# A change to a kernel

A Trainium2 kernel in raw Bass. Each change is traced through the code before it is run; then its result is given, and at the end why.

## The inputs

From the reference program:

~~~python
D_MODEL = 1024
BATCH = 1
SEQ = 512
DEPTH = 2
D_MIX = D_MODEL
HEAD_DIM = 64
D_SC = D_MIX // 4
D_ATT = D_MIX // 2
D_CC = D_MIX // 4
N_Q_HEADS = D_ATT // HEAD_DIM
N_KV_HEADS = 2
GQA_GROUP = N_Q_HEADS // N_KV_HEADS
SC_WIDTH = 3
CC_WIDTH = 31
WINDOW = 128
BLOCK = 128
ROPE_THETA = 10000.0
D_FF = 2816
LN_EPS = 1e-5
ALPHA = (2.0 * DEPTH) ** 0.25
BETA = (8.0 * DEPTH) ** -0.25
IN_SIZES = (D_SC, D_SC, D_SC, N_Q_HEADS * HEAD_DIM, N_KV_HEADS * HEAD_DIM, N_KV_HEADS * HEAD_DIM, D_CC, D_CC)
D_IN = sum(IN_SIZES)
IN_OFFSETS = tuple(int(v) for v in np.cumsum(IN_SIZES)[:-1])
MEM_LEN = 256
EPS = 1e-6
MIX_WIDTH = D_MODEL
ML_HEADS = 4
ML_WIDTH = MIX_WIDTH // 2
ML_HD = ML_WIDTH // ML_HEADS
ML_CHUNK = 64
RG_WIDTH = MIX_WIDTH - ML_WIDTH
RG_BLOCKS = 4
RG_BW = RG_WIDTH // RG_BLOCKS
RG_CONV = 4
RG_C = 8.0
IN_COLS = 4 * ML_WIDTH + 2 * ML_HEADS + 2 * RG_WIDTH
SW_HEADS = 16
SW_KV_HEADS = 4
SW_HD = D_MODEL // SW_HEADS
SW_GROUP = SW_HEADS // SW_KV_HEADS
def setup_inputs(seed=0):
    out = dict(first_inputs(seed))
    for name, value in second_inputs(seed + 1).items():
        if name != "x":
            out[name + "_2"] = value
    return out
def setup_inputs(seed=0):
    import zlib
    import numpy as np
    out = dict(_drawn_inputs(seed))
    spreads = {}
    factors = {'attn_sink': 8.0,
     'ev_conv_b_2': 2.675,
     'ev_rg_ba_2': 34.715,
     'ev_rg_bx_2': 8.0,
     'od_sinks_2': 2.948,
     'g_mix_post_2': 3.426,
     'g_x_pre_2': 4.019,
     'g_x_post_2': 9.208,
     'g_ff_pre_2': 14.373,
     'g_ff_post_2': 15.449}
    for name, (base, spread) in spreads.items():
        noise = np.random.default_rng([zlib.crc32(name.encode()), seed]).standard_normal(out[name].shape)
        drawn = base * np.exp(spread * noise) if base else spread * noise
        out[name] = __import__('jax').numpy.asarray(drawn.astype(out[name].dtype))
    for name, factor in factors.items():
        out[name] = (out[name] * factor).astype(out[name].dtype)
    return out
~~~

## The kernel

This version passes the check below. Parts that the changes do not touch are left out, as marked.

~~~python
import math
from contextlib import ExitStack
import numpy as np
import concourse.bass as bass
from concourse import mybir
F32 = mybir.dt.float32
F32R = mybir.dt.float32r
I32 = mybir.dt.int32
ALU = mybir.AluOpType
ACT = mybir.ActivationFunctionType
AX = mybir.AxisListType.X
P = 128
T = 512
D = 1024
KD = 8
NB = 4
# ... lines 17 to 22 left out
RAW = 3
SPL = 4
# ... lines 25 to 47 left out
             ("ev_rg_ba_2", 4), ("ev_rg_bx_2", 4), ("ev_rg_lambda_2", 4)]
V_OFF = {}
V_W = 0
for _n, _s in VEC_SIZES:
    V_OFF[_n] = V_W
# ... lines 53 to 58 stand in the diff
    if isinstance(keys, str):
        yield keys
    else:
        for k in keys:
            yield from flat(k)
class Ring:
    def __init__(self, items):
        self.q = [(i, ()) for i in items]
    def take(self):
        return self.q.pop(0)
    def give(self, item, *keys):
        self.q.append((item, keys))
class Counts:
# ... lines 72 to 75 left out
    def tag(self, sem, key):
        self.n[sem] += 1
        self.found[key] = (sem, self.n[sem])
        return 1
    def tag_dma(self, sem, key):
        self.n[sem] += 16
        self.found[key] = (sem, self.n[sem])
        return 16
    def at(self, key):
        if self.known is None:
            return None, 0
        sem, n = self.known[key]
        return self.sems[sem], n
    def own(self, sem):
        return self.sems[sem], self.n[sem]
class Once:
    def __init__(self, eng):
        self.eng, self.seen = eng, {}
    def wait_ge(self, sem, n):
        if n and self.seen.get(id(sem), 0) < n:
            self.eng.wait_ge(sem, n)
            self.seen[id(sem)] = n
class Tiles:
    def __init__(self, nc, es):
        def sb(name, shape, dt=F32):
            return es.enter_context(nc.sbuf_tensor(name, shape, dt))
# ... lines 102 to 111 left out
        self.M0 = sb("M0", [P, KD, T])
        self.M1 = sb("M1", [P, KD, T])
        self.raw = [sb(f"raw{i}", [P, KD, P]) for i in range(RAW)]
# ... lines 115 to 138 left out
class Stats:
# ... lines 140 to 142 left out
        self.s2, self.f2 = walk.tmp.take()
        if mean:
            self.s1, self.f1 = walk.tmp.take()
    def add(self, ap, key, eng="dve"):
# ... lines 147 to 160 left out
        ap, key, q, a = self.tail
# ... lines 162 to 180 left out
        ap, key, q, a = self.tail or (None,) * 4
# ... lines 182 to 206 left out
class Walk:
    def __init__(self, tiles, d, units_in):
# ... lines 209 to 212 left out
        self.psum = Ring(tiles.banks)
# ... lines 214 to 219 left out
        self.xs = [None] * KD
# ... lines 221 to 223 left out
        self.hid_free = [()] * 16
# ... lines 225 to 228 left out
        self.hs = [None] * KD
# ... lines 230 to 235 left out
    def uid(self, name):
        self.n_uid += 1
        return f"{name}#{self.n_uid}"
    def nothing(self, *a, **kw):
        pass
    load_unit = split_unit = load_x = load_constants = wait_constants = load_small = store = nothing
    p_first = p_last = p_split = p_square = p_sum_dve = p_sum_pool = nothing
    p_column_sums = rstd = p_broadcast = p_copy_act = p_copy_dve = p_mul = nothing
    p_center_add = p_center_sum = p_center_sub = nothing
    p_bn_scale = p_bn_affine = p_bn_lo = p_scaled_hi = p_scaled_lo = p_post_scale = p_post_add = nothing
    p_silu = p_gated = p_squared = p_residual = p_to_y = nothing
    p_rope = p_turn4 = p_score = p_exps = p_norm = p_turn = p_value = nothing
    p_tap = p_sigmoid = p_cc_norm = p_silu_ln = nothing
# ... lines 249 to 255 stand in the diff
        i = self.u
        self.u += 1
        if self.units_in is None:
            self.units.append((*w, k0, nk, c0))
            return i
# ... lines 261 to 285 left out
    def project_group(self, cols, xs, k0=0, order=None):
        nk = len(xs)
# ... lines 288 to 290 left out
        for w, c0 in cols:
            u = self.next_unit(w, c0, k0, nk, base)
            us.append((u, *self.psum.take()))
        for n_k, k in enumerate(order or range(nk)):
            if xs[k] is None:
                self.drain()
            h, l, lo = xs[k][:3]
            hi = xs[k][-1]
# ... lines 299 to 302 left out
    def project(self, w, c0, xs, k0=0):
        return self.project_group([(w, c0)], xs, k0)[0]
    def stream(self, cols, xs):
        todo = list(cols)
        got = []
        def start(order=None):
            got.extend(self.project_group(todo[:LEAD], xs, 0, order))
        def nxt():
            if not got:
                got.extend(self.project_group(todo[:1], xs))
            todo.pop(0)
            return got.pop(0)
        nxt.start = start
        return nxt
    def split(self, hi, lo, src, *after):
        k = self.uid("split")
        self.p_split(k, hi, lo, src, after)
        return k
# ... lines 321 to 324 left out
    def sum_dve(self, out, a, b, after):
        k = self.uid("sum")
        self.p_sum_dve(k, out, a, b, after)
        return k
    def sum_pool(self, out, a, b, after):
        k = self.uid("sum")
        self.p_sum_pool(k, out, a, b, after)
        return k
    def column_sums(self, tb, nt, at, i, blocks, x, after):
        k = self.uid("colsum")
        self.p_column_sums(k, tb, nt, at, i, blocks, x, after)
        return k
    def broadcast(self, bank, blocks, c, o, after):
        k = self.uid("bcast")
        self.p_broadcast(k, bank, blocks, c, o, after)
        return k
    def copy_act(self, out, in_, *after):
        k = self.uid("copy")
        self.p_copy_act(k, out, in_, after)
        return k
    def copy_dve(self, out, in_, *after):
        k = self.uid("copy")
        self.p_copy_dve(k, out, in_, after)
        return k
# ... lines 349 to 354 stand in the diff
            self.tmp.give(a, *keys)
    def reclaim(self, aps):
        ids = [id(a) for a in aps]
        got = [keys for a, keys in self.tmp.q if id(a) in ids]
        assert len(got) == len(aps)
        self.tmp.q = [x for x in self.tmp.q if id(x[0]) not in ids]
        return got
    def m_enter(self):
        return [self.hid_free[s] for s in range(KD, 16)] + [self.m_last]
    def m_leave(self, *keys):
        for s in range(KD, 16):
            self.hid_free[s] = keys
# ... lines 367 to 370 left out
    def center(self):
        XR = self.t.XR
        s, f = self.tmp.take()
        k = self.uid("center")
# ... lines 375 to 380 left out
        bank, bf = self.psum.take()
# ... lines 382 to 388 left out
    def block_norm(self, l, which, nxt=None):
# ... lines 390 to 416 left out
    def scaled_split(self, m, name, l):
# ... lines 418 to 420 left out
        def lo():
# ... lines 422 to 448 left out
    def ffn(self, w_up, w_down, nf, gated, take, extra=None):
# ... lines 450 to 456 left out
        nxt = self.stream(cols, self.xs)
# ... lines 458 to 464 left out
        def up(c):
            nonlocal rr_used
            for j in chunks[c]:
                s = (c % 2) * KD + j % KD
                hi, lo = self.hid[s]
                h, f2 = self.tmp.take()
                q, f1 = self.tmp.take()
# ... lines 472 to 497 left out
        def down(c):
            src = [self.hid[(c % 2) * KD + j % KD] + (ready[j],) for j in chunks[c]]
# ... lines 500 to 533 left out
    def rope(self, bank, key, scale, outs, *free):
        a_, f1 = self.tmp.take()
        b_, f2 = self.tmp.take()
        k = self.uid("rope")
        self.p_rope(k, bank, scale, outs, a_, b_, key, f1, f2, free)
        self.psum.give(bank, f"{k}.a")
        keys = [f"{k}.{i}" for i in range(len(outs))]
        self.tmp.give(a_, keys)
        self.tmp.give(b_, keys)
        return keys
    def value_rows(self, bank, key, out, rr, *free):
# ... lines 545 to 550 left out
        def rest():
            vb, vf = self.psum.take()
            k = self.uid("turn4")
            self.p_turn4(k, vb, q, (a, vf))
            self.tmp.give(q, k)
            v = self.copy_dve(out, vb[:, :].rearrange("p (b c) -> p b c", b=NB), k, *free)
            self.psum.give(vb, v)
            return v
        return rest
    def attention(self, heads, H, blocks, mask, sink, outs, done, on_act=False):
        S, C, PT, obank = {}, {}, {}, {}
# ... lines 562 to 568 stand in the diff
            bank, f = self.psum.take()
            s, sf = self.tmp.take()
            self.p_score(f"{a}.{h}.{b}", bank, s, C[h][0], b, nk * P, q[:, b * P:(b + 1) * P],
                         k[:, k0 * P:(k0 + nk) * P], mask[:, c0:c0 + nk * P], (f, qk), (sf, C[h][1]))
            self.psum.give(bank, f"{a}.{h}.{b}.max")
# ... lines 574 to 580 stand in the diff
            if b == NB - 1:
                self.sm_ring.give(C[h][0], [f"{a}.{h}.{i}.norm" for i in range(NB)])
        def turn(h, b):
            w = blocks(b)[1] * P
            s = S.pop((h, b))
            bank, f = self.psum.take()
            pt, pf = self.tmp.take()
            k = f"{a}.{h}.{b}"
            self.p_turn(k, bank, s, pt, w, f, pf)
            self.tmp.give(s, f"{k}.turn")
# ... lines 591 to 608 stand in the diff
                yield
            for lag, f in ((NORM, norm), (VALUE, value), (0, score), (TURN, turn)):
                if 0 <= n - lag < H * NB:
                    f(*divmod(n - lag, NB))
            if n < H * NB and n % NB == NB - 1:
# ... lines 614 to 624 stand in the diff
        nxt = self.stream([(w, m * P) for m in range(KD)], self.hs)
        nxt.start(order)
        self.drain()
        if finish:
            finish()
# ... lines 630 to 632 left out
        for s in range(KD):
            self.hid_free[s] = t
    def conv(self, acc, src, taps, pad, bias, key, *free):
# ... lines 636 to 638 left out
        for j in order:
            s = j - pad
            lo, hi = max(0, -s), min(T, T - s)
            k = self.uid("tap")
            self.p_tap(k, acc[:, lo:hi], src[:, lo + s:hi + s], f(j), bias, last is None,
                       (key, free) if last is None else last)
            last = k
            yield last
    def mixer1(self, l):
        t = self.t
        Y, M0, M1, vec, hid = t.Y, t.M0, t.M1, t.vec, self.hid
        self.hs[:] = [None] * KD
# ... lines 651 to 657 stand in the diff
        self.lend(extra[4:], menter)
# ... lines 659 to 677 stand in the diff
            q, f = self.tmp.take()
            k = self.uid("gate")
            self.p_sigmoid(k, q, gb, (gt, f))
            self.psum.give(gb, k)
            ab, at = nxt()
# ... lines 683 to 685 left out
            gens.append(self.conv(Y[:, 2 + i, :], Y[:, i, :],
# ... lines 687 to 768 left out
    def mixer2(self):
        t = self.t
        Y, M0, M1, hid, sm, VT = t.Y, t.M0, t.M1, self.hid, t.sm, t.VT
        self.hs[:] = [None] * KD
        w = ("ev_w_in_2", 0)
        menter = self.m_enter()
# ... lines 775 to 778 left out
        nxt = self.stream([(w, c) for c in cols], self.xs)
# ... lines 780 to 788 left out
        FP, f1 = self.tmp.take()
        E_, f2 = self.tmp.take()
# ... lines 791 to 871 left out
        for h in range(4):
            if h == 3:
                menter = [menter, self.reclaim(third)]
# ... lines 875 to 879 left out
            tq = self.mul(M0[:, h, :], qb[:, :], rr[:, :], qt, menter, rrt)
# ... lines 881 to 885 left out
            kb, kt = nxt()
# ... lines 887 to 911 left out
        def weights_of(h, s):
            tq, tk, tv, to = qkvo[h]
# ... lines 914 to 985 left out
    def rope_tables(self, after):
        k = self.uid("table")
        pi_, f = self.tmp.take()
        self.load_small("pos", f"{k}.pos", pi_[:, :].bitcast(I32), self.d["pos"], f)
        an, f1 = self.tmp.take()
        k_, f2 = self.tmp.take()
        for i in range(15):
            self.p_table(k, i, pi_, an, k_, (f"{k}.pos", f1, f2), after)
# ... lines 994 to 997 left out
        self.table_keys = (f"{k}.14", f"{k}.cos")
    def swa(self):
        t = self.t
        Y, M0, M1 = t.Y, t.M0, t.M1
        self.hs[:] = [None] * KD
# ... lines 1003 to 1009 stand in the diff
            pass
        self.p_scale_tables(rr, (self.table_keys, rrt))
        extra = [Y[:, i, :] for i in range(4, 8)] + [M1[:, i, :] for i in (6, 7)]
        self.lend(extra[:4], yf)
        self.lend(extra[4:], menter)
        mem = Memory(self, 1, Y[:, 0:4, :], yf)
# ... lines 1016 to 1024 stand in the diff
        def query(i):
# ... lines 1026 to 1038 stand in the diff
        query(0)
        self.fill_with(self.attention(heads, 16, lambda b: (max(b - 1, 0), 2 - (b == 0), P if b == 0 else 0), t.M2m,
                                      lambda h: t.CT[:, C_SINK + 16 + h:C_SINK + 17 + h], self.to_hidden(0), done),
                       EVERY2, DELAY2)
        key(1)
        vts.append(v_rest())
# ... lines 1045 to 1048 left out
        vts.append(v_rest())
        self.tmp.give(rr, vts[1])
# ... lines 1051 to 1065 left out
    def memory_rms(self):
        raw = self.t.Y[:, 0:4, :]
# ... lines 1068 to 1081 left out
    def cross(self, l, mem):
        t = self.t
        Y, M0, M1, hid = t.Y, t.M0, t.M1, self.hid
        KT = M1[:, 0:4, :].rearrange("p a (b t) -> p (a b) t", b=2)
        VR = M1[:, 4:8, :].rearrange("p (m a) t -> p m (a t)", m=2)
        kt = [mem.moved[m // 2] for m in range(KD)]
        vt = mem.moved[KD - 1]
        self.hs[:] = [None] * KD
        menter = self.m_enter()
        tq = []
        nxt = self.stream([(("w_xq_2", l), m * P) for m in range(KD)], self.xs)
# ... lines 1093 to 1096 left out
        S, C = {}, {}
# ... lines 1098 to 1122 left out
        def value(h):
            o = 4 * (h % 2)
            for j in range(2):
# ... lines 1126 to 1130 left out
                hi, lo = hid[s]
# ... lines 1132 to 1200 left out
class Memory:
    def __init__(self, walk, l, raw, *free):
        self.w, self.l, self.at = walk, l, ("w_xkv_2", l)
# ... lines 1204 to 1207 left out
        self.ms, self.kt, self.vt, self.pend = [], [], [], None
# ... lines 1209 to 1236 left out
        bank, key = w.project(self.at, D + m * P, self.ms)
# ... lines 1238 to 1243 left out
    def turn(self):
# ... lines 1245 to 1249 left out
        bank, free = w.psum.take()
        k = f"{self.k}.turn{m}"
        w.p_mem_turn(k, bank, q, (c, free))
        w.tmp.give(q, k)
        out = w.t.XM[:, 4:8, :].rearrange("p (m a) t -> p m (a t)", m=2)[:, :, m * P:(m + 1) * P]
        self.vt.append(w.copy_act(out, bank[:, 0:256].rearrange("p (b c) -> p b c", b=2), k, w.x_free, self.raw_done))
        w.psum.give(bank, self.vt[-1])
    def move(self):
        w = self.w
        self.turn()
        menter = w.m_enter()
        self.moved = []
        for a in range(KD):
            keys = self.kt[2 * a:2 * a + 2] if a < 4 else self.vt
            k = f"{self.k}.move{a}"
            w.p_move(k, w.t.M1[:, a, :], w.t.XM[:, a, :], (keys, menter))
            self.moved.append(k)
        w.x_used([self.last, self.moved[-1]])
class Engine(Walk):
    def __init__(self, eng, counts, tiles, d, units_in):
        super().__init__(tiles, d, units_in)
        self.e, self.hold = eng, Once(eng)
        self.at, self.tag, self.tag_dma, self.own = counts.at, counts.tag, counts.tag_dma, counts.own
        self.s = counts.sems
class Sync(Engine):
# ... lines 1275 to 1284 stand in the diff
    def load_constants(self):
        self.e.dma_start(self.t.CT[:, :], self.d["consts"]).then_inc(self.s["ct"], self.tag_dma("ct", "ct.c"))
        self.e.dma_start(self.t.VT[:, :], self.d["vecs"]).then_inc(self.s["ct"], self.tag_dma("ct", "ct"))
    def load_small(self, sem, key, out, src, after):
        for f in flat(after):
            self.hold.wait_ge(*self.at(f))
        self.e.dma_start(out, src).then_inc(self.s[sem], self.tag_dma(sem, key))
    def store(self, m, key):
# ... lines 1293 to 1295 left out
        if m == KD - 1:
            self.hold.wait_ge(*self.own("out"))
class Tensor(Engine):
    def wait_constants(self):
        self.hold.wait_ge(*self.at("ct"))
    def p_first(self, us, k, n, first, h, hi):
        e, hold, at, t = self.e, self.hold, self.at, self.t
        for u, bank, free in us:
            if first:
                hold.wait_ge(*at(f"lo.{u}"))
                for f in flat(free):
# ... lines 1307 to 1312 left out
        e, hold, at, t = self.e, self.hold, self.at, self.t
        for f in flat(lo):
            hold.wait_ge(*at(f))
        for u, bank, free in us:
# ... lines 1317 to 1354 left out
    def p_value(self, key, out, vs, pt, after):
        self.hold.wait_ge(*self.at(f"{key}.pt"))
        for f in flat(after):
            self.hold.wait_ge(*self.at(f))
        for i, v in enumerate(vs):
            m = self.e.matmul(out, v, pt[:, i * P:(i + 1) * P], start=i == 0, stop=i == len(vs) - 1)
        m.then_inc(self.s["pe"], self.tag("pe", f"{key}.value"))
# ... lines 1362 to 1376 left out
        for o, src, ready in ((0, G, f"{kk}.a"), (16, L_, f"{kk}.e")):
# ... lines 1378 to 1397 left out
    def p_weights(self, k, h, s, mb, sbk, ex, pe_after, dve_after, col):
        M0, t0 = self.t.M0, s * P
        for f in flat(pe_after):
            self.hold.wait_ge(*self.at(f))
        self.e.matmul(sbk[:, 0:T - t0], M0[:, 4 + h, t0:t0 + P], M0[:, h, t0:T], start=True, stop=True).then_inc(
# ... lines 1403 to 1448 left out
class Scalar(Engine):
    def wait_constants(self):
        self.hold.wait_ge(*self.at("ct"))
    def split_unit(self, i):
        nk, r, s = self.units_in[i][3], i % RAW, i % SPL
        self.hold.wait_ge(*self.at(f"raw.{i}"))
        if i >= SPL:
            self.hold.wait_ge(*self.at(f"mm.{i - SPL}"))
        self.e.activation(self.t.wh[s][:, 0:nk, :], self.t.raw[r][:, 0:nk, :], ACT.Copy).then_inc(
            self.s["hi"], self.tag("hi", f"hi.{i}"))
    def p_split(self, k, hi, lo, src, after):
        for f in flat(after):
            self.hold.wait_ge(*self.at(f))
        self.e.activation(hi, src, ACT.Copy).then_inc(self.s["act"], self.tag("act", f"{k}.hi"))
# ... lines 1463 to 1470 left out
    def rstd(self, k, c, tb, nt, blocks, n, e, mean, after):
# ... lines 1472 to 1476 left out
        else:
            self.e.activation(c[:, 0:w], c[:, 24:24 + w], ACT.Sqrt, bias=self.t.eps(e), scale=1.0 / n).then_inc(
                self.s["act"], self.tag("act", f"{k}.sd"))
    def p_bn_affine(self, k, m, q, g, b, halves, x_free):
        e, hold, at, t = self.e, self.hold, self.at, self.t
        hold.wait_ge(*at(f"{k}.q"))
        if halves:
            for f in flat(x_free):
                hold.wait_ge(*at(f))
            e.activation(t.XH[:, m, :], q[:, :], ACT.Identity, bias=b, scale=g).then_inc(
                self.s["act"], self.tag("act", f"{k}.h"))
        e.activation(t.XR[:, m, :], q[:, :], ACT.Identity, bias=b, scale=g).then_inc(
            self.s["act"], self.tag("act", f"{k}.x"))
    def p_scaled_hi(self, k, m, g, after):
        for f in flat(after):
            self.hold.wait_ge(*self.at(f))
        self.e.activation(self.t.XH[:, m, :], self.t.XR[:, m, :], ACT.Copy, scale=g).then_inc(
# ... lines 1494 to 1503 left out
    def p_rope(self, k, bank, scale, outs, a_, b_, key, f1, f2, free):
        self.hold.wait_ge(*self.at(key))
        for f in flat(f2):
            self.hold.wait_ge(*self.at(f))
        for q in range(4):
            o, i = 32 * q, 32 * (q ^ 1)
            sw = self.e.activation(b_[o:o + 32, :], bank[i:i + 32, :], ACT.Copy)
        sw.then_inc(self.s["act"], self.tag("act", f"{k}.sw"))
    def p_exps(self, k, c, tiles, sink, last):
        self.hold.wait_ge(*self.at(f"{k}.m"))
        self.e.activation(c[:, 12:16], c[:, 4:8], ACT.Exp, bias=sink)
        for b, s in enumerate(tiles):
            x = self.e.activation(s, s, ACT.Exp, bias=c[:, 4 + b:5 + b], accum_out=c[:, 8 + b:9 + b])
        x.then_inc(self.s["act"], self.tag("act", f"{k}.exp"))
    def p_norm(self, k, b, c, s, on_act):
        if on_act:
            self.hold.wait_ge(*self.at(f"{k}.rs"))
            self.e.activation(s, s, ACT.Copy, scale=c[:, 20 + b:21 + b]).then_inc(
                self.s["act"], self.tag("act", f"{k}.{b}.norm"))
    def p_turn(self, key, bank, s, pt, w, free, pf):
# ... lines 1524 to 1526 left out
        self.e.activation(pt[:, 0:w], bank[:, 0:w], ACT.Copy).then_inc(self.s["act"], self.tag("act", f"{key}.pt"))
# ... lines 1528 to 1531 left out
    def p_silu_ln(self, k, q, ap, g, b, after):
        for f in flat(after):
            self.hold.wait_ge(*self.at(f))
        self.e.activation(q[:, :], ap, ACT.Silu, bias=b, scale=g).then_inc(self.s["act"], self.tag("act", k))
    def p_gate_columns(self, kk, G, W_, cb, z, zz, after, wf, zf):
        v = W_[:, 32:48]
        self.hold.wait_ge(*self.at(f"{kk}.abs"))
        self.e.activation(v, v, ACT.Exp, scale=-1.0).then_inc(self.s["act"], self.tag("act", f"{kk}.exp"))
    def p_gate_rows(self, kk, G, W_, FP, E_, L_, cb, free):
        self.hold.wait_ge(*self.at(f"{kk}.l"))
        self.e.activation(L_[0:4, :], L_[0:4, :], ACT.Exp, scale=-1.0).then_inc(
            self.s["act"], self.tag("act", f"{kk}.e"))
    def p_lambda(self, k, s1, z, zz, after):
        self.hold.wait_ge(*self.at(f"{k}.abs"))
        self.e.activation(s1[:, 0:4], s1[:, 0:4], ACT.Exp, scale=-1.0).then_inc(
# ... lines 1547 to 1559 left out
    def p_lru_3(self, k, r_, th, free):
# ... lines 1561 to 1564 left out
        self.hold.wait_ge(*self.own("act"))
        self.e.activation(r_[:, :], r_[:, :], ACT.Exp, scale=-1.0).then_inc(self.s["act"], self.tag("act", f"{k}.ex"))
# ... lines 1567 to 1584 left out
    def p_table(self, k, i, pi_, an, k_, start, after):
# ... lines 1586 to 1592 left out
    def p_mem_hi(self, k, hi, src, after):
        for f in flat(after):
            self.hold.wait_ge(*self.at(f))
        self.e.activation(hi, src, ACT.Copy).then_inc(self.s["act"], self.tag("act", k))
    def p_xscore(self, k, h, b, bank, s, c, KT, after, cf, sf):
# ... lines 1598 to 1600 left out
        self.e.activation(s[:, 0:256], bank[:, 0:256], ACT.Exp, bias=c[:, 4 + b:5 + b], scale=1.0 / 16,
                          accum_out=c[:, 8 + b:9 + b]).then_inc(self.s["act"], self.tag("act", f"{k}.exp"))
    def p_xturn(self, k, bank, s, out, free, pt_free):
# ... lines 1604 to 1606 left out
        self.e.activation(out, bank[:, 0:256].rearrange("p (i q) -> p i q", i=2), ACT.Copy).then_inc(
            self.s["act"], self.tag("act", f"{k}.pt"))
class Pool(Engine):
    def wait_constants(self):
        self.hold.wait_ge(*self.at("ct"))
    def p_sum_pool(self, k, out, a, b, after):
# ... lines 1613 to 1626 stand in the diff
        self.e.tensor_copy(out, src).then_inc(self.s["pool"], self.tag("pool", k))
class Vector(Engine):
    def wait_constants(self):
        self.hold.wait_ge(*self.at("ct"))
    def split_unit(self, i):
        nk, r, s = self.units_in[i][3], i % RAW, i % SPL
        wh, wl, raw = (x[:, 0:nk, :] for x in (self.t.wh[s], self.t.wl[s], self.t.raw[r]))
        self.hold.wait_ge(*self.at(f"hi.{i}"))
        self.e.tensor_tensor(wl, raw, f32(wh), ALU.subtract).then_inc(self.s["lo"], self.tag("lo", f"lo.{i}"))
    def p_split(self, k, hi, lo, src, after):
        self.hold.wait_ge(*self.at(f"{k}.hi"))
        self.e.tensor_tensor(lo, src, f32(hi), ALU.subtract).then_inc(self.s["dve"], self.tag("dve", k))
    def p_sum_dve(self, k, out, a, b, after):
        for f in flat(after):
            self.hold.wait_ge(*self.at(f))
        self.e.tensor_tensor(out, a, b, ALU.add).then_inc(self.s["dve"], self.tag("dve", k))
# ... lines 1643 to 1650 left out
    def rstd(self, k, c, tb, nt, blocks, n, e, mean, after):
        v, hold, w, dve = self.e, self.hold, blocks, self.s["dve"]
# ... lines 1653 to 1655 left out
        v.tensor_reduce(c[:, 24:24 + g], tb[:, 0:nt * g].rearrange("p (g i) -> p g i", i=nt), AX, ALU.add).then_inc(
            dve, self.tag("dve", f"{k}.read"))
        if mean:
            hold.wait_ge(*self.own("dve"))
            v.tensor_scalar(c[:, 8:8 + w], c[:, 28:28 + w], 1.0 / n, None, ALU.mult).then_inc(
                dve, self.tag("dve", f"{k}.mean"))
            hold.wait_ge(*self.own("dve"))
            v.scalar_tensor_tensor(out=c[:, 12:12 + w], in0=c[:, 8:8 + w], scalar=-1.0, in1=c[:, 8:8 + w],
                                   op0=ALU.mult, op1=ALU.mult).then_inc(dve, self.tag("dve", f"{k}.m2"))
            hold.wait_ge(*self.own("dve"))
            v.scalar_tensor_tensor(out=c[:, 16:16 + w], in0=c[:, 24:24 + w], scalar=1.0 / n, in1=c[:, 12:12 + w],
                                   op0=ALU.mult, op1=ALU.add).then_inc(dve, self.tag("dve", f"{k}.v0"))
            hold.wait_ge(*self.own("dve"))
# ... lines 1669 to 1672 left out
        if mean:
            hold.wait_ge(*self.own("dve"))
            v.tensor_tensor(c[:, 20:20 + w], c[:, 8:8 + w], c[:, 4:4 + w], ALU.mult).then_inc(
                dve, self.tag("dve", f"{k}.mr"))
    def p_center_add(self, key, out, a, b, after):
        for f in flat(after):
            self.hold.wait_ge(*self.at(f))
        self.e.tensor_tensor(out, a, b, ALU.add).then_inc(self.s["dve"], self.tag("dve", key))
    def p_center_sub(self, key, bank, x, after):
        for f in flat(after):
            self.hold.wait_ge(*self.at(f))
        self.e.scalar_tensor_tensor(out=x, in0=bank[:, :], scalar=-1.0 / D, in1=x, op0=ALU.mult, op1=ALU.add).then_inc(
            self.s["dve"], self.tag("dve", key))
    def p_bn_scale(self, k, m, q, rb, mb, after, mt):
# ... lines 1687 to 1690 left out
        self.hold.wait_ge(*self.own("dve"))
# ... lines 1692 to 1701 left out
    def p_scaled_lo(self, k, m, g, x_free):
        t = self.t
        self.hold.wait_ge(*self.at(f"{k}.hi"))
        for f in flat(x_free):
            self.hold.wait_ge(*self.at(f))
        self.e.scalar_tensor_tensor(out=t.XL[:, m, :], in0=t.XR[:, m, :], scalar=g, in1=f32(t.XH[:, m, :]),
                                    op0=ALU.mult, op1=ALU.subtract).then_inc(self.s["dve"], self.tag("dve", f"{k}.lo"))
    def p_post_scale(self, key, m, rb, g, after):
        Y = self.t.Y[:, m, :]
# ... lines 1711 to 1714 left out
    def p_post_add(self, key, m, after):
# ... lines 1716 to 1718 left out
        self.e.tensor_tensor(XR, XR, self.t.Y[:, m, :], ALU.add).then_inc(self.s["dve"], self.tag("dve", key))
# ... lines 1720 to 1729 left out
    def p_residual(self, k, m, bank, first, after):
# ... lines 1731 to 1733 left out
        if first:
            self.e.scalar_tensor_tensor(out=XR, in0=XR, scalar=ALPHA, in1=bank[:, :], op0=ALU.mult,
                                        op1=ALU.add).then_inc(self.s["dve"], self.tag("dve", k))
        else:
            self.e.tensor_tensor(XR, XR, bank[:, :], ALU.add).then_inc(self.s["dve"], self.tag("dve", k))
    def p_to_y(self, k, m, bank, first, after):
        Y = self.t.Y[:, m, :]
# ... lines 1741 to 1744 left out
        else:
            self.e.tensor_tensor(Y, Y, bank[:, :], ALU.add).then_inc(self.s["dve"], self.tag("dve", k))
    def p_rope(self, k, bank, scale, outs, a_, b_, key, f1, f2, free):
        e, hold, dve, t = self.e, self.hold, self.s["dve"], self.t
        hold.wait_ge(*self.at(f"{k}.sw"))
        for f in flat(f1):
            hold.wait_ge(*self.at(f))
        e.scalar_tensor_tensor(out=a_[:, :], in0=bank[:, :], scalar=scale, in1=t.COS, op0=ALU.mult,
                               op1=ALU.mult).then_inc(dve, self.tag("dve", f"{k}.a"))
        e.scalar_tensor_tensor(out=b_[:, :], in0=b_[:, :], scalar=scale, in1=t.SIN, op0=ALU.mult,
                               op1=ALU.mult).then_inc(dve, self.tag("dve", f"{k}.b"))
# ... lines 1756 to 1762 stand in the diff
        self.hold.wait_ge(*self.at(f"{key}.mm"))
        for f in flat(free):
            self.hold.wait_ge(*self.at(f))
        self.e.tensor_tensor_reduce(s[:, 0:w], bank[:, 0:w], mask, 1.0, -3e38, ALU.add, ALU.max, c[:, b:b + 1]).then_inc(
            self.s["dve"], self.tag("dve", f"{key}.max"))
    def p_exps(self, k, c, tiles, sink, last):
        self.hold.wait_ge(*self.at(last))
        self.e.tensor_scalar(c[:, 4:8], c[:, 0:4], sink, -1.0, ALU.max, ALU.mult).then_inc(
            self.s["dve"], self.tag("dve", f"{k}.m"))
    def p_norm(self, k, b, c, s, on_act):
        e, hold, dve = self.e, self.hold, self.s["dve"]
        if b == 0:
            hold.wait_ge(*self.at(f"{k}.exp"))
            e.tensor_tensor(c[:, 16:20], c[:, 8:12], c[:, 12:16], ALU.add).then_inc(dve, self.tag("dve", f"{k}.den"))
            hold.wait_ge(*self.own("dve"))
# ... lines 1778 to 1792 left out
    def p_cc_norm(self, k, ap, rb, mb, after, mt):
# ... lines 1794 to 1796 left out
        self.hold.wait_ge(*self.own("dve"))
        self.hold.wait_ge(*self.at(mt))
        self.e.tensor_tensor(ap, ap, mb[:, :], ALU.subtract).then_inc(self.s["dve"], self.tag("dve", f"{k}.n"))
    def log1p(self, k, e_, out, z, zz, after):
        v, hold, dve = self.e, self.hold, self.s["dve"]
        for f in flat(after):
            hold.wait_ge(*self.at(f))
        v.tensor_scalar(z, e_, 2.0, None, ALU.add).then_inc(dve, self.tag("dve", f"{k}.l0"))
        hold.wait_ge(*self.own("dve"))
        v.reciprocal(z, z).then_inc(dve, self.tag("dve", f"{k}.l1"))
        hold.wait_ge(*self.own("dve"))
        v.tensor_tensor(z, z, e_, ALU.mult).then_inc(dve, self.tag("dve", f"{k}.l2"))
        hold.wait_ge(*self.own("dve"))
        v.tensor_tensor(zz, z, z, ALU.mult).then_inc(dve, self.tag("dve", f"{k}.l3"))
        hold.wait_ge(*self.own("dve"))
        v.tensor_scalar(out, zz, 2.0 / 17, 2.0 / 15, ALU.mult, ALU.add).then_inc(dve, self.tag("dve", f"{k}.l4"))
        for n in (13, 11, 9, 7, 5, 3, 1):
            hold.wait_ge(*self.own("dve"))
            v.tensor_tensor(out, out, zz, ALU.mult).then_inc(dve, self.tag("dve", f"{k}.m{n}"))
            hold.wait_ge(*self.own("dve"))
            v.tensor_scalar(out, out, 2.0 / n, None, ALU.add).then_inc(dve, self.tag("dve", f"{k}.a{n}"))
        hold.wait_ge(*self.own("dve"))
        v.tensor_tensor(out, out, z, ALU.mult).then_inc(dve, self.tag("dve", f"{k}.log"))
        hold.wait_ge(*self.own("dve"))
    def p_gate_in(self, k, G, gb, rr, after):
# ... lines 1822 to 1825 left out
        self.hold.wait_ge(*self.own("dve"))
        self.e.tensor_scalar(G[0:8, :], G[0:8, :], self.t.VT[0:8, V_BI:V_BI + 1], None, ALU.add).then_inc(
            self.s["dve"], self.tag("dve", k))
    def p_gate_columns(self, kk, G, W_, cb, z, zz, after, wf, zf):
        e, hold, dve = self.e, self.hold, self.s["dve"]
# ... lines 1831 to 1834 left out
        hold.wait_ge(*self.own("dve"))
# ... lines 1836 to 1843 left out
    def p_gate_rows(self, kk, G, W_, FP, E_, L_, cb, free):
        e, hold, dve = self.e, self.hold, self.s["dve"]
# ... lines 1846 to 1848 left out
        hold.wait_ge(*self.own("dve"))
        hold.wait_ge(*self.at(f"{kk}.lft"))
        e.tensor_tensor_scan(FP[0:4, :], E_[0:4, :], cb[0:4, :], 0.0, ALU.mult, ALU.add).then_inc(
            dve, self.tag("dve", f"{kk}.fp"))
        hold.wait_ge(*self.own("dve"))
        e.tensor_tensor(G[0:4, :], G[0:4, :], FP[0:4, :], ALU.subtract).then_inc(dve, self.tag("dve", f"{kk}.a"))
        hold.wait_ge(*self.own("dve"))
        e.tensor_tensor_scan(E_[0:4, :], G[0:4, :], G[0:4, :], 0.0, ALU.max, ALU.max).then_inc(
            dve, self.tag("dve", f"{kk}.M"))
        hold.wait_ge(*self.own("dve"))
        e.tensor_tensor(L_[0:4, :], FP[0:4, :], E_[0:4, :], ALU.add).then_inc(dve, self.tag("dve", f"{kk}.l"))
# ... lines 1860 to 1863 left out
    def p_lambda(self, k, s1, z, zz, after):
        e, hold, dve = self.e, self.hold, self.s["dve"]
# ... lines 1866 to 1873 left out
        hold.wait_ge(*self.own("dve"))
        e.tensor_tensor(s1[:, 8:12], s1[:, 8:12], s1[:, 16:20], ALU.add).then_inc(dve, self.tag("dve", f"{k}.sp"))
        hold.wait_ge(*self.own("dve"))
# ... lines 1877 to 1883 left out
    def p_lru_4(self, k, dd, th, free):
# ... lines 1885 to 1887 left out
        self.e.tensor_scalar(dd[:, :], th[:, :], 1.0, None, ALU.add).then_inc(self.s["dve"], self.tag("dve", f"{k}.d0"))
        self.hold.wait_ge(*self.own("dve"))
# ... lines 1890 to 1894 left out
    def p_lru_6(self, k, r_, i_, dd, y):
# ... lines 1896 to 1898 left out
        self.hold.wait_ge(*self.own("dve"))
        self.hold.wait_ge(*self.at(f"{k}.ex"))
        self.e.tensor_tensor_scan(y, r_[:, :], i_[:, :], 0.0, ALU.mult, ALU.add).then_inc(
# ... lines 1902 to 1908 left out
    def p_weights(self, k, h, s, mb, sbk, ex, pe_after, dve_after, col):
# ... lines 1910 to 1912 left out
        self.e.scalar_tensor_tensor(out=ex[:, 0:P], in0=mb[:, t0:t0 + P], scalar=-1.0, in1=self.t.CAU, op0=ALU.mult,
                                    op1=ALU.add).then_inc(self.s["dve"], self.tag("dve", f"{k}.g0"))
# ... lines 1915 to 1918 left out
    def p_ratio(self, k, h, c, db_, ecol, after, col):
        e, hold, dve = self.e, self.hold, self.s["dve"]
# ... lines 1921 to 1923 left out
        hold.wait_ge(*self.own("dve"))
        e.scalar_tensor_tensor(out=c[:, 4:8], in0=c[:, 0:4], scalar=-1.0, in1=c[:, 0:4], op0=ALU.mult,
                               op1=ALU.max).then_inc(dve, self.tag("dve", f"{k}.abs"))
        hold.wait_ge(*self.own("dve"))
# ... lines 1928 to 1930 left out
        hold.wait_ge(*self.own("dve"))
        e.reciprocal(c[:, 12:16], c[:, 8:12]).then_inc(dve, self.tag("dve", f"{k}.rc"))
    def p_gather(self, k, dn, o, rb, nb_, after, td):
# ... lines 1934 to 1937 left out
        self.hold.wait_ge(*self.own("dve"))
        self.hold.wait_ge(*self.at(td))
        self.e.tensor_tensor(dn[:, :], dn[:, :], nb_[:, :], ALU.mult).then_inc(self.s["dve"], self.tag("dve", f"{k}.u2"))
    def p_table(self, k, i, pi_, an, k_, start, after):
        e, hold, dve = self.e, self.hold, self.s["dve"]
        big, lim = 12582912.0, 3.1415925
        if i == 0:
# ... lines 1945 to 1947 left out
            hold.wait_ge(*self.own("dve"))
            e.tensor_scalar(an[:, :], an[:, :], self.t.CT[:, C_INV:C_INV + 1], None, ALU.mult).then_inc(
                dve, self.tag("dve", f"{k}.an"))
        hold.wait_ge(*self.own("dve"))
# ... lines 1952 to 1972 left out
    def p_scale_tables(self, rr, after):
# ... lines 1974 to 1978 left out
        self.hold.wait_ge(*self.own("dve"))
# ... lines 1980 to 1984 left out
    def p_mem_lo(self, k, lo, src, hi, after):
        self.hold.wait_ge(*self.at(after))
        self.e.tensor_tensor(lo, src, f32(hi), ALU.subtract).then_inc(self.s["dve"], self.tag("dve", k))
    def p_xscore(self, k, h, b, bank, s, c, KT, after, cf, sf):
# ... lines 1989 to 1993 left out
        self.hold.wait_ge(*self.own("dve"))
# ... lines 1995 to 1997 left out
        e, hold, dve = self.e, self.hold, self.s["dve"]
# ... lines 1999 to 2013 left out
def build(nc, d, known, units_in):
    with ExitStack() as es:
        tiles = Tiles(nc, es)
# ... lines 2017 to 2038 left out
def constants():
# ... lines 2040 to 2043 left out
    half = 32
# ... lines 2045 to 2093 left out
~~~

## The check

Each version is built for the chip and then run in the instruction-level simulator with its race detector on. The run must end, and the outputs must be finite and agree with the reference within bounds. A version can fail by a data race, a semaphore race, a deadlock, NaN or inf, wrong values, a read of memory that it has not written, or a refusal by the build. The simulator fills memory that was never written with NaN and refuses most reads of bytes that still belong to an earlier tile.

## Change 1, to the kernel above

~~~diff
--- before.py
+++ after.py
@@ -53,6 +53,10 @@
     V_W += _s
 V_BI = V_W
 V_W += 2
+PAIRED = {"w_out": (2, 6), "od_w_o_2": (0, 8)}
+def pair_columns(c, i):
+    c += 512 * (i // 4) + 64 * (i % 4)
+    return c, c + 256
 def f32(ap):
     return ap.bitcast(F32)
 def flat(keys):
@@ -249,7 +253,7 @@
     p_gate_in = p_gate_columns = p_gate_rows = p_gate_cols = p_lambda = nothing
     p_lru_1 = p_lru_2 = p_lru_3 = p_lru_4 = p_lru_5 = p_lru_6 = p_lru_7 = p_sigmoid_own = nothing
     p_mrow = p_weights = p_products = p_ratio = p_spread = p_gather = nothing
-    p_table = p_scale_tables = p_memory_fold = nothing
+    p_zero = p_table = p_scale_tables = p_memory_fold = nothing
     p_mem_normed = p_mem_hi = p_mem_lo = p_mem_turn = p_move = nothing
     p_xscore = p_xnorm = p_xturn = p_xvalue = nothing
     def next_unit(self, w, c0, k0, nk, base):
@@ -349,6 +353,10 @@
     def mul(self, out, a, b, *after):
         k = self.uid("mul")
         self.p_mul(k, out, a, b, after)
+        return k
+    def zero(self, ap, *after):
+        k = self.uid("zero")
+        self.p_zero(k, ap, after)
         return k
     def lend(self, aps, *keys):
         for a in aps:
@@ -562,7 +570,7 @@
         NORM, TURN, VALUE = 5, 7, 9
         a = self.uid("att")
         def score(h, b):
-            q, k, v, tile, p0, qk, vk = heads[h]
+            q, k, v, tile, p0, qk, vk, n = heads[h]
             k0, nk, c0 = blocks(b)
             if b == 0:
                 C[h] = self.sm_ring.take()
@@ -574,7 +582,7 @@
             S[h, b] = s
         def exps(h):
             tiles = [(S[h, b][:, 0:blocks(b)[1] * P]) for b in range(NB)]
-            self.p_exps(f"{a}.{h}", C[h][0], tiles, sink(h), f"{a}.{h}.{NB - 1}.max")
+            self.p_exps(f"{a}.{h}", C[h][0], tiles, sink(heads[h][-1]), f"{a}.{h}.{NB - 1}.max")
         def norm(h, b):
             s = S[h, b]
             self.p_norm(f"{a}.{h}", b, C[h][0], s[:, 0:blocks(b)[1] * P], on_act)
@@ -591,18 +599,17 @@
             self.psum.give(bank, f"{k}.pt")
             PT[h, b] = pt
         def value(h, b):
-            q, k, v, tile, p0, qk, vk = heads[h]
+            q, k, v, tile, p0, qk, vk, n = heads[h]
             k0, nk, c0 = blocks(b)
             pt = PT.pop((h, b))
-            if tile not in obank:
-                obank[tile] = self.psum.take()
-            bank, f = obank[tile]
+            if b == 0:
+                obank[h] = self.psum.take()
+            bank, f = obank[h]
             key = f"{a}.{h}.{b}"
-            self.p_value(key, bank[p0:p0 + 64, b * P:(b + 1) * P], [v(k0 + i) for i in range(nk)], pt,
-                         (f, vk[0][vk[1]]))
+            self.p_value(key, bank[:, b * P:(b + 1) * P], [v(k0 + i) for i in range(nk)], pt, (f, vk[0][vk[1]]))
             self.tmp.give(pt, f"{key}.value")
-            if b == NB - 1 and (h == H - 1 or heads[h + 1][3] != tile):
-                self.psum.give(bank, outs(tile, bank, f"{key}.value"))
+            if b == NB - 1:
+                self.psum.give(bank, outs(tile, p0, bank, f"{key}.value"))
             done[0] = f"{key}.value"
         for n in range(H * NB + VALUE):
             while n < H * NB and len(heads) <= n // NB:
@@ -614,11 +621,14 @@
                 exps(n // NB)
             yield
     def to_hidden(self, tile0):
-        def outs(tile, bank, key):
+        half = {}
+        def outs(tile, p0, bank, key):
             s = tile0 + tile
             hi, lo = self.hid[s]
-            r = self.split(hi, lo, bank[:, :], key, self.hid_free[s])
-            self.hs[s] = (hi, lo, r)
+            r = self.split(hi[p0:p0 + 64, :], lo[p0:p0 + 64, :], bank[p0:p0 + 64, :], key, self.hid_free[s])
+            half[s, p0] = r
+            if len([x for x in half if x[0] == s]) == 2:
+                self.hs[s] = (hi, lo, (half[s, 0], half[s, 64]))
             return r
         return outs
     def out_project(self, w, take, order=None, finish=None):
@@ -651,7 +661,9 @@
         w = ("w_in", l)
         menter = self.m_enter()
         yf = self.y_free
-        nxt = self.stream([(w, i * P) for i in (10, 11, 6, 7, 14, 12, 8, 15, 13, 9, 2, 4, 0, 3, 5, 1)], self.xs)
+        q = [pair_columns(6 * P, i) for i in range(4)]
+        nxt = self.stream([(w, c) for c in (10 * P, 11 * P, q[0], q[1], 14 * P, 12 * P, q[2], 15 * P, 13 * P, q[3],
+                                            2 * P, 4 * P, 0, 3 * P, 5 * P, P)], self.xs)
         nxt.start()
         extra = [Y[:, i, :] for i in range(4, 8)] + [M1[:, i, :] for i in range(4, 8)]
         self.lend(extra[:4], yf)
@@ -659,19 +671,17 @@
         heads = []
         vr = M0[:, 6, :].rearrange("p (b c) -> p b c", b=NB)
         kb, kt = nxt()
-        kd_t = self.rope(kb, kt, 1.0, [(M0[0:64, 4, :], 0, 64), (M0[64:128, 4, :], 0, 64),
-                                       (M0[0:64, 5, :], 64, 64), (M0[64:128, 5, :], 64, 64)], menter)
+        kd_t = [self.zero(M0[64:128, 4, :], menter), self.zero(M0[0:64, 5, :], menter)]
+        kd_t += self.rope(kb, kt, 1.0, [(M0[0:64, 4, :], 0, 64), (M0[64:128, 5, :], 64, 64)], menter)
         vb, vt = nxt()
         v_rest = self.value_rows(vb, vt, vr, None, menter)
         v_t = []
         def query(i):
             qb, qt = nxt()
             q_t = self.rope(qb, qt, 0.125, [(M0[:, i, :], 0, P)], menter)
-            for h in (2 * i, 2 * i + 1):
-                p0 = 64 * (h % 2)
-                g = h // 4
-                heads.append((M0[p0:p0 + 64, i, :], M0[p0:p0 + 64, 4 + g, :],
-                              lambda b, g=g: vr[:, b, 64 * g:64 * g + 64], i, p0, (kd_t, q_t), (v_t, 0)))
+            for g in range(2):
+                heads.append((M0[:, i, :], M0[:, 4 + g, :], lambda b: vr[:, b, :], i, 64 * g, (kd_t, q_t), (v_t, 0),
+                              4 * g + i))
         gens, last = [], [None, None]
         def gate(i):
             gb, gt = nxt()
@@ -1003,7 +1013,8 @@
         w = ("od_w_qkv_2", 0)
         menter = self.m_enter()
         yf = self.y_free
-        nxt = self.stream([(w, i * P) for i in (8, 10, 0, 9, 1, 2, 11, 3, 4, 5, 6, 7)], self.xs)
+        q = [pair_columns(0, i) for i in range(8)]
+        nxt = self.stream([(w, c) for c in (8 * P, 10 * P, q[0], 9 * P, q[1], q[2], 11 * P, *q[3:])], self.xs)
         nxt.start()
         rr, rrt = self.pre_scale()
         for _ in self.tables:
@@ -1016,9 +1027,9 @@
         kts, vts, heads = [], [], []
         def key(i):
             kb, kt = nxt()
-            kts.append(self.rope(kb, kt, 1.0, [(M1[0:64, 2 * i, :], 0, 64), (M1[64:128, 2 * i, :], 0, 64),
-                                               (M1[0:64, 2 * i + 1, :], 64, 64), (M1[64:128, 2 * i + 1, :], 64, 64)],
-                                 menter))
+            zeros = [self.zero(M1[64:128, 2 * i, :], menter), self.zero(M1[0:64, 2 * i + 1, :], menter)]
+            kts.append([zeros, self.rope(kb, kt, 1.0, [(M1[0:64, 2 * i, :], 0, 64), (M1[64:128, 2 * i + 1, :], 64, 64)],
+                                         menter)])
         def val(i):
             vb, vt = nxt()
             return self.value_rows(vb, vt, M1[:, 4 + i, :].rearrange("p (b c) -> p b c", b=NB), (rr, rrt), menter)
@@ -1026,13 +1037,11 @@
             qb, qt = nxt()
             self.x_used(qt)
             tq = self.rope(qb, qt, 0.125, [(M0[:, i, :], 0, P)], menter)
-            for h in (2 * i, 2 * i + 1):
-                p0 = 64 * (h % 2)
-                g = h // 4
-                vr = M1[:, 4 + g // 2, :].rearrange("p (b c) -> p b c", b=NB)
-                heads.append((M0[p0:p0 + 64, i, :], M1[p0:p0 + 64, g, :],
-                              lambda b, g=g, vr=vr: vr[:, b, 64 * (g % 2):64 * (g % 2) + 64], i, p0,
-                              (kts[g // 2], tq), (vts, g // 2)))
+            n = i // 4
+            vr = M1[:, 4 + n, :].rearrange("p (b c) -> p b c", b=NB)
+            for g in range(2):
+                heads.append((M0[:, i, :], M1[:, 2 * n + g, :], lambda b, vr=vr: vr[:, b, :], i, 64 * g,
+                              (kts[n], tq), (vts, n), 8 * n + 4 * g + i % 4))
         done = [None]
         key(0)
         v_rest = val(0)
@@ -1275,10 +1284,29 @@
     def load_unit(self, i):
         name, l, k0, nk, c0 = self.units_in[i]
         s = i % RAW
+        raw, w, sem = self.t.raw[s], self.d[name][l], f"raw{s}"
         if i >= RAW:
             self.hold.wait_ge(*self.at(f"lo.{i - RAW}"))
-        src = self.d[name][l][k0 * P:(k0 + nk) * P, c0:c0 + P].rearrange("(k p) c -> p k c", p=P)
-        self.e.dma_start(self.t.raw[s][:, 0:nk, :], src).then_inc(self.s[f"raw{s}"], self.tag_dma(f"raw{s}", f"raw.{i}"))
+        if isinstance(c0, tuple):
+            for j, c in enumerate(c0):
+                src = w[k0 * P:(k0 + nk) * P, c:c + 64].rearrange("(k p) c -> p k c", p=P)
+                self.e.dma_start(raw[:, 0:nk, 64 * j:64 * j + 64], src).then_inc(
+                    self.s[sem], self.tag_dma(sem, f"raw.{i}"))
+        elif name in PAIRED:
+            a, b = PAIRED[name]
+            for k, n in ((0, a), (b, KD - b)):
+                if n:
+                    src = w[k * P:(k + n) * P, c0:c0 + P].rearrange("(k p) c -> p k c", p=P)
+                    self.e.dma_start(raw[:, k:k + n, :], src).then_inc(self.s[sem], self.tag_dma(sem, f"raw.{i}"))
+            for k in range(a, b, 4):
+                for j in range(2):
+                    r = k * P + 256 * j
+                    src = w[r:r + 256, c0:c0 + P].rearrange("(i p) c -> p i c", p=64)
+                    self.e.dma_start(raw[64 * j:64 * j + 64, k:k + 4, :], src).then_inc(
+                        self.s[sem], self.tag_dma(sem, f"raw.{i}"))
+        else:
+            src = w[k0 * P:(k0 + nk) * P, c0:c0 + P].rearrange("(k p) c -> p k c", p=P)
+            self.e.dma_start(raw[:, 0:nk, :], src).then_inc(self.s[sem], self.tag_dma(sem, f"raw.{i}"))
     def load_x(self, k):
         xT = self.d["xT"].rearrange("(k p) t -> p k t", p=P)
         self.e.dma_start(self.t.XR[:, k, :], xT[:, k, :]).then_inc(self.s[f"x{k}"], self.tag_dma(f"x{k}", f"x.{k}"))
@@ -1613,14 +1641,12 @@
         for f in flat(after):
             self.hold.wait_ge(*self.at(f))
         self.e.tensor_tensor(out, a, b, ALU.add).then_inc(self.s["pool"], self.tag("pool", k))
-    def p_rope(self, k, bank, scale, outs, a_, b_, key, f1, f2, free):
-        for i, (ap, p0, n) in enumerate(outs):
-            if i > 1:
-                self.hold.wait_ge(*self.at(f"{k}.b"))
-                for f in flat(free):
-                    self.hold.wait_ge(*self.at(f))
-                self.e.tensor_tensor(ap, a_[p0:p0 + n, :], b_[p0:p0 + n, :], ALU.add).then_inc(
-                    self.s["pool"], self.tag("pool", f"{k}.{i}"))
+    def p_zero(self, k, ap, after):
+        for f in flat(after):
+            self.hold.wait_ge(*self.at(f))
+        self.hold.wait_ge(*self.own("pool"))
+        self.e.memset(ap, 0.0).then_inc(self.s["pool"], self.tag("pool", k))
+        self.hold.wait_ge(*self.own("pool"))
     def p_move(self, k, out, src, after):
         for f in flat(after):
             self.hold.wait_ge(*self.at(f))
@@ -1756,7 +1782,7 @@
         hold.wait_ge(*self.own("dve"))
         for f in flat(free):
             hold.wait_ge(*self.at(f))
-        for i, (ap, p0, n) in enumerate(outs[:2]):
+        for i, (ap, p0, n) in enumerate(outs):
             e.tensor_tensor(ap, a_[p0:p0 + n, :], b_[p0:p0 + n, :], ALU.add).then_inc(
                 dve, self.tag("dve", f"{k}.{i}"))
     def p_score(self, key, bank, s, c, b, w, q, k, mask, after, free):
~~~

### Trace

1. Hunks in order.
   - `PAIRED` and `pair_columns`: new constants for weight rows and query columns.
   - `p_zero` joins the no-op list, and `zero` makes a key `zero#n`.
   - `attention`: head tuples gain `n`, the sink is indexed by `n`, and one output bank is taken per head. `p_value` writes all 128 partitions.
   - `to_hidden`: splits half of hid[s] per head.
   - `mixer1`: paired query columns, zero-padded K in M0 tiles 4 and 5, full-width V.
   - `swa`: the same, with M1 tiles 0..3 for K.
   - `load_unit`: several DMAs per unit on `raw{s}`.
   - Pool: `p_rope` is removed and `p_zero` added.
   - Vector `p_rope`: writes all outs.

2. Query columns. In mixer1, `pair_columns(6 * P, i)` gives (768, 1024), (832, 1088), (896, 1152), (960, 1216) for i=0..3. Q starts at 3*256 = 768, so tile i holds head i in partitions 0:64 and head 4+i in 64:128. The tuple's last field is `4 * g + i`, which agrees. In swa, i=0 gives (0, 256), i=3 gives (192, 448), i=4 gives (512, 768) and i=7 gives (704, 960). These are heads 0/4, 3/7, 8/12 and 11/15, and `8 * n + 4 * g + i % 4` gives the same. The KV head is head//4 = 2n+g.

3. Stream order. Mixer1 formerly had 10,11,6,7,14,12,8,15,13,9,2,4,0,3,5,1; the new list has q[0..3] where 6,7,8,9 stood. Swa formerly had 8,10,0,9,1,2,11,3,4..7; the new list is 8P,10P,q0,9P,q1,q2,11P,q3..q7. Each `nxt()` therefore meets the same kind of column.

4. K tiles. The K projection holds two KV heads in partitions 0:64 and 64:128. `(M0[0:64, 4, :], 0, 64)` and `(M0[64:128, 5, :], 64, 64)` keep each in its place. The score contracts all 128 partitions: for g=0, head i times K0 plus head 4+i times zero. Are the other halves written before the read? `self.zero(M0[64:128, 4, :], menter)` and `self.zero(M0[0:64, 5, :], menter)` cover all T columns. Their keys sit in `kd_t`, which goes into qk and to `p_score` in `(f, qk)`. The PE body of `p_score` is left out, but it receives the same nested argument that already carried lists. In swa, `kts.append([zeros, self.rope(...)])` nests one level more, and `flat` recurses. Tiles 2i and 2i+1 for i=0,1 are M1 0..3; V is in 4 and 5, and lent scratch is 6 and 7. Nothing overlaps.

5. Zeroing against old readers. `p_zero` waits on every key of `menter`, which is the hid_free entries of 8..15 plus `m_last`. The removed Pool writes of the same tiles waited on the same `free`. The memset and the Vector rope write disjoint partition halves, so neither needs the other. A float32 memset in SBUF at start partition 0 or 64 by Pool touches no PSUM, and the Trainium skill's GPSIMD page lists memset among that engine's operations. Pool's cores are not ordered by consecutive instructions; the two `own("pool")` waits drain around the memset.

6. Removed Pool `p_rope`. Its waits on `{k}.b` and `free` go with its writes. Do the keys `{k}.2` and `{k}.3` have remaining users? `keys` is built from `len(outs)`, now 2 or 1, and Vector tags exactly those in `enumerate(outs)`. Vector already waits own dve and `free` before the loop. The inputs a_ and b_ share a start partition, 0 or 64.

7. DMA counts. A paired unit issues j=0,1: semaphore +32, with `raw.i` tagged twice so that the last count stands. For `w_out` with (a,b)=(2,6), k=0,n=2 and k=6,n=2 give two DMAs, and k=2 with j=0,1 gives two more: +64. For `od_w_o_2` with (0,8), both plain pieces have n=0 and are skipped; k=0,4 with j=0,1 give four: +64. Can a wait pass early, given the skill's warning about two DMAs sharing a semaphore? Scalar waits the final total, reachable only once every increment has landed. The next load into that slot waits `lo.{i - RAW}`, which follows hi, which follows the full raw count. No other batch is in flight, so the suspicion fails.

8. Coverage and rows. Paired columns fill raw[:, 0:nk, 0:64] and 64:128, the whole tile. `w_out`: r = 256 + 256j, rows rearranged `(i p) c -> p i c` with p=64, so raw[64j:64j+64, 2+i] holds rows 256+256j+64i. Hidden tile 2+i holds head i low and head 4+i high, features 256+64i and 512+64i: equal. For `od_w_o_2`, k=4 gives r=512 and 768, tile 4+i holding heads 8+i and 12+i: equal. Source and destination are both [64, 4, 128]. The branch ignores k0 and nk, but `out_project` streams all KD entries of `self.hs` with k0=0, so nk=8. Dim 0 is the only partition step on the SBUF side.

9. Value. `v` is now [128, 128] and the output is `bank[:, b * P:(b + 1) * P]`, 128 partitions. Partitions 0:64 hold V head 2n and 64:128 hold 2n+1. `bank[p0:p0 + 64, :]` with p0=64g takes the right one. The other half is finite and unused. V rows are complete through `vk`, since the value copy writes both heads. Start flags clear bits only, so finished blocks in the bank remain, and each block's group closes before the next begins.

10. Bank ring. b=0 takes a bank and b=3 returns it with the split key; h=0 takes at n=9 and returns at n=12, h=1 takes at n=13. At most one output bank is held, as with the old per-tile bank, so the ring is no emptier at its worst. The returned key is the Vector half of the split, which itself waits for Scalar's hi, so both bank readers are covered.

11. Hidden halves. Heads arrive g=0 then g=1 for each tile. `half[s, 0]` is set first, then `half[s, 64]`, and only then is `self.hs[s]` filled with a tuple of two keys. Until then `xs[k] is None` drains. Hi, lo and PSUM slices share start partition 0 or 64, so the two-input Vector subtract is legal.

12. Is a tuple key accepted? `hi = xs[k][-1]` is that tuple, passed to `p_first`, while `lo` goes to `p_last`, which has `for f in flat(lo)`. The wait on `hi` in `p_first` lies in the left-out lines, so it cannot be closed there; nothing printed shows a bare lookup.

13. Timing of lists. `kts[n]` is read eagerly with n=i//4, the same index as the old g//2; `(vts, n)` is read late at the value step. The sink uses `heads[h][-1]`, the true head number, so the swa column C_SINK+16+head is right. The mixer1 sink call is left out but takes the same argument.

14. Weighing. No printed line leaves a byte unwritten, a count short or a permutation mismatched. The riskiest new access is the score's read of the padded K half. The keys of `zero` in `kd_t` and `kts` close it. The remaining doubt is the unprinted wait on `hi` in `p_first`. The forecast is that the version passes.

Verdict before the run: it passes the check (chance of passing: 85 in 100).

### Result

The version passed the check. It also gave the right result on a Trainium2 chip.

## Why change 1 passed

A near version failed with a data race:

~~~text
RaceCondition: Serialization hazard (Pool instruction with Q7 core 4 writing SBUF partitions 64-79 then Pool instruction with Q7 core 0 writing SBUF partitions 64-79): the earlier instruction is Pool instruction #11 and engine Pool is only synchronized with Pool instructions through #10 when the current instruction issues; two Q7 cores both reading, or both writing, the same 16 SBUF partitions at the same time can corrupt data and hang the Pool engine (seen on trn2 hardware). Make the Pool engine wait for the earlier instruction's completion before it issues the current one.
Earlier instruction:
[cut]
~~~

From that version to this one:

~~~diff
--- before.py
+++ after.py
@@ -1645,5 +1645,7 @@
         for f in flat(after):
             self.hold.wait_ge(*self.at(f))
+        self.hold.wait_ge(*self.own("pool"))
         self.e.memset(ap, 0.0).then_inc(self.s["pool"], self.tag("pool", k))
+        self.hold.wait_ge(*self.own("pool"))
     def p_move(self, k, out, src, after):
         for f in flat(after):
~~~

The easiest place to break was `p_zero` on Pool. `zero` is called on `M0[64:128, 4, :]`, then on `M0[0:64, 5, :]`, and likewise on M1 tiles in swa. In a Pool compute instruction the Q7 cores count from the operand's start partition. A memset starting at 64 therefore has core 0 on partitions 64-79, while a Pool instruction starting at 0 and reaching that far has core 4 there.

The message names that pair: core 4 writing 64-79 in Pool instruction #11, then core 0 writing 64-79, with Pool synchronized only through #10. The near version differs only by lacking the two `self.hold.wait_ge(*self.own("pool"))` lines. The wait before the memset makes Pool wait for #11. The second instruction is likely a memset at start 64; its text is cut.

The wait after the memset guards the opposite order, a start-64 memset followed by a Pool instruction starting at 0. No run isolates it. `after` cannot serve: it carries `menter`, the keys of the tile's old users, which need not include the latest Pool instruction.

The rule is in the message; the Trainium skill's GPSIMD page supports it by saying that consecutive Pool instructions are not a barrier between Q7 cores. The keys of `zero` in `kd_t` and `kts` order the padding before the scores.

The trace in hindsight. Step 5 decided it: it cited the unordered Pool cores and both `own("pool")` waits. It was thin: it never worked out that core 0 of a start-64 memset meets core 4 of a start-0 instruction on 64-79, and step 14 ranked the padded K read as the riskiest access. Step 12 rested on the left-out wait on `hi` in `p_first`, step 4 on the left-out PE body of `p_score`, and step 13 on the unprinted sink call in mixer1. The pass, with the right result on the chip, settles these doubts for this version. The chip was not shown running the near version.

To carry over. When a change adds a Pool instruction starting at a partition other than 0, work out which Q7 core serves each 16 partitions in it and in its Pool neighbours on both sides, and check that Pool waits for completion wherever the cores differ.
